# A change to a kernel

A Trainium2 kernel in raw Bass. Each change is traced through the code before it is run; then its result is given, and at the end why.

## The inputs

From the reference program:

~~~python
D_MODEL = 2048
BATCH = 1
SEQ = 256
DEPTH = 2
HEAD_DIM = 128
N_SLOTS = D_MODEL // HEAD_DIM
N_EVEN = (DEPTH + 1) // 2
N_ODD = DEPTH // 2
NSA_HEADS = 8
NSA_GROUPS = 2
NSA_HPG = NSA_HEADS // NSA_GROUPS
CMP_BLOCK = 32
CMP_STRIDE = 16
CMP_HIDDEN = 256
SEL_BLOCK = 64
SEL_TOP_N = 16
WINDOW = 512
MLA_HEADS = 8
MLA_Q_RANK = 512
MLA_KV_RANK = 256
MLA_NOPE = 128
MLA_ROPE = 64
MLA_V = 128
DSA_HEADS = 16
DSA_KV_HEADS = 4
IDX_HEADS = 16
IDX_DIM = 64
IDX_ROPE = 32
DSA_TOPK_MAX = 256
REL_BUCKETS = 32
REL_MAX_DIST = 128
FFN_HIDDEN = 4096
CONV_WIDTH = 3
ROPE_THETA = 10000.0
EPS = 1e-6
Q_BLOCK = 128
NEG = -1e30
FORCE = 1e9
EVEN_COLS = NSA_HEADS * HEAD_DIM + 6 * NSA_GROUPS * HEAD_DIM + 3 * NSA_HEADS + MLA_Q_RANK + MLA_KV_RANK + MLA_ROPE
EVEN_OUT = NSA_HEADS * HEAD_DIM + MLA_HEADS * MLA_V
ODD_COLS = DSA_HEADS * HEAD_DIM + 2 * DSA_KV_HEADS * HEAD_DIM + IDX_HEADS * IDX_DIM + IDX_DIM + IDX_HEADS
ODD_OUT = DSA_HEADS * HEAD_DIM
~~~

The reference program's inputs, by name, type and shape:

~~~text
x: float32 [1, 256, 2048]
c: float32 [1, 2048]
rel_bias: float32 [32, 16]
ada_w: float32 [2, 2, 2048, 6144]
ada_b: float32 [2, 2, 6144]
norm_g: float32 [2, 2, 2048]
ev_w_in: float32 [1, 2048, 3416]
ev_w_out: float32 [1, 2048, 2048]
nsa_qk_g: float32 [1, 2, 128]
cmp_pe: float32 [1, 2, 32, 128]
cmp_w1: float32 [1, 2, 4096, 256]
cmp_b1: float32 [1, 2, 256]
cmp_w2: float32 [1, 2, 256, 128]
cmp_b2: float32 [1, 2, 128]
mla_q_norm_g: float32 [1, 512]
mla_kv_norm_g: float32 [1, 256]
mla_w_uq: float32 [1, 512, 1536]
mla_w_ukv: float32 [1, 256, 2048]
mla_nope_g: float32 [1, 2, 128]
mla_rope_g: float32 [1, 2, 64]
od_w_in: float32 [1, 2048, 4176]
od_w_out: float32 [1, 2048, 2048]
dsa_qk_g: float32 [1, 2, 128]
ffn_w_up: float32 [2, 2048, 8192]
ffn_conv_w: float32 [2, 3, 8192]
ffn_conv_b: float32 [2, 8192]
ffn_w_down: float32 [2, 4096, 2048]
~~~

## The kernel

This version passes the check below. Parts that the changes do not touch are left out, as marked.

~~~python
import math
from contextlib import ExitStack, contextmanager
import numpy as np
import concourse.bass as bass
from concourse import mybir
F32 = mybir.dt.float32
F32R = mybir.dt.float32r
ALU = mybir.AluOpType
ACT = mybir.ActivationFunctionType
AX_X = mybir.AxisListType.X
P = 128
D = 2048
S = 256
ST = S // P
KT = D // P
HD = 128
# ... lines 17 to 23 stand in the diff
NCMP = S // CMP_STRIDE - 1
FFN = 4096
FT = FFN // P
# ... lines 27 to 39 left out
NB = 512
UK = 1
LATENT = E_COLS - E_GATE
EV_BLOCKS = ((E_KV, NB), (E_KV + NB, NB), (E_KV + 2 * NB, NB), (E_GATE, LATENT // 2), (E_GATE + LATENT // 2, LATENT // 2), (0, NB), (NB, NB))
# ... lines 44 to 48 left out
RING = 8
UNIT = UK * NB
ROWS = {}
# ... lines 52 to 101 left out
        self.handle, self.n = handle, 0
class Lane:
    def __init__(self, eng):
        self.eng, self.last = eng, None
    def done(self, ins, sig):
        ins.then_inc(sig.handle, 1)
        sig.n = sig.n + 1
        self.last = (sig, sig.n)
    def after(self):
        if self.last is not None:
            self.eng.wait_ge(self.last[0].handle, self.last[1])
    @contextmanager
    def loop(self, start, end, per, tail):
        base = {s: s.n for s in per}
        assert base[tail] > 0
        self.after()
        with self.eng.Fori(start, end) as i:
            for s, k in per.items():
                s.n = base[s] + (i - start) * k
            self.last = (tail, tail.n)
            yield i
        for s, k in per.items():
            s.n = base[s] + k * (end - start)
        self.last = (tail, tail.n)
# ... lines 126 to 128 left out
    at, native, plan, skipped = 0, 0, {}, {}
# ... lines 130 to 144 left out
def trunk_program(nc, x, c, rel_bias, ada_w, ada_b, norm_g, ev_w_in, ev_w_out, nsa_qk_g, cmp_pe, cmp_w1, cmp_b1,
# ... lines 146 to 148 left out
    PLAN, SKIPPED = weight_plan()
    MIX, MIX_LATE = even_middle()
    assert len(MIX + MIX_LATE) == PLAN["ev_out"] - PLAN["ev_mid"]
    def mix_end(*unit):
        return PLAN["ev_mid"] + (MIX + MIX_LATE).index(unit) + 1
    def nth(name, u, k):
        return UK * (PLAN[name] + u - SKIPPED[name]) + k + 1
    PAIRS_BEFORE = {(0, "in"): 0, (1, "in"): 8, (1, "out"): 16, (2, "in"): 32, (3, "in"): 40, (3, "out"): 48}
    GATE_SUMS = (0, 2, 3, 5, 6)
    ctx = ExitStack()
    with ctx:
        def sb(name, shape, dt=F32):
            return ctx.enter_context(nc.sbuf_tensor(name, shape, dt))
        def sem(name):
            return ctx.enter_context(nc.semaphore(name))
# ... lines 164 to 172 stand in the diff
        ring_hi = sb("ring_hi", [P, RING, UNIT], F32R)
        with nc.sbuf_tensor("ring", [P, RING, UNIT], F32) as ring:
            pass
        ring_lo = sb("ring_lo", [P, RING, UNIT], F32R)
        con = sb("con", [P, C_COLS])
        prm = sb("prm", [P, PRM])
        ropeg = sb("ropeg", [P, 2 * ROPE])
        ones = sb("ones", [P, P])
        cs = sb("cs", [P, KT])
        cs_now = sb("cs_now", [P, 6])
        cw_now = sb("cw_now", [P, 2, 4, 2, 4])
        modc = sb("modc", [P, 2, KT])
        xst = sb("xst", [P, 4, ST])
        st = sb("st", [P, 64])
        nmx = sb("nmx", [P, 3, 2])
        sm = sb("sm", [P, 3, 2])
        rw = sb("rw", [P, 3, 2])
        cbias = sb("cbias", [P, ST, NCMP, NSA_H])
        gs = sb("gs", [P, 3])
# ... lines 192 to 197 stand in the diff
        wide, side, kT, kpT, qT, knT, qpT, L, PT = layout(
            ("wide", [P, NORMED], F32),
            ("side", [P, 7168], F32),
            ("kT", [P, 4, S], F32), ("kpT", [ROPE, S], F32), ("qT", [P, 2, S], F32), ("knT", [P, S], F32),
            ("qpT", [ROPE, S], F32),
            ("L", [P, 4, 3 * P], F32),
            ("PT", [P, 2, 3 * P], F32))
        _, first_ring = layout(("below_first_ring", [P, NORMED + 7168], F32), ("first_ring", [P, 2, D], F32))
        _, hT_hi = layout(("below_hT_hi", [P, SPLIT], F32), ("hT_hi", [P, KT, S], F32R))
        actF, = layout(("actF", [P, FT * S], F32))
# ... lines 208 to 218 stand in the diff
        valid = con[:, C_VALID:C_VALID + ST]
        ev = wide[:, 0:ST * E_COLS].rearrange("p (t n) -> p t n", t=ST)
        od = wide[:, 0:ST * O_COLS].rearrange("p (t n) -> p t n", t=ST)
# ... lines 222 to 239 left out
        quarters = hT[:, 0:2, :]
# ... lines 241 to 245 left out
        isc = side[:, 1792:1792 + 384]
        iwk = side[:, 2176:2176 + 384]
        _, selm, ident_r = layout(("below_selm", [P, NORMED + 2560], F32), ("selm", [P, 3 * P], F32R),
# ... lines 249 to 259 stand in the diff
        x_in = sem("x_in")
        rows_in = sem("rows_in")
        c_in, buckets_in = sem("c_in"), sem("buckets_in")
        landed = [sem(f"landed{s}") for s in range(RING)]
# ... lines 264 to 266 left out
        unit_used = sig("unit_used")
        dve_s = sig("dve_s")
        ada_used = sig("ada_used")
        acc_clear = sig("acc_clear")
        sums_done, sums_row, cols_done = sig("sums_done"), sig("sums_row"), sig("cols_done")
        hi_ok, lo_ok = sig("hi_ok"), sig("lo_ok")
        h_hi, h_lo = sig("h_hi"), sig("h_lo")
        prm_T = sig("prm_T")
        prm_ok = sig("prm_ok")
        cs_ok, ones_ok = sig("cs_ok"), sig("ones_ok")
        modc_ok = sig("modc_ok")
        xsq, xsd, xn_ok, xn_act = sig("xsq"), sig("xsd"), sig("xn_ok"), sig("xn_act")
        xT = sig("xT")
        hT_act, hT_dve = sig("hT_act"), sig("hT_dve")
# ... lines 281 to 286 stand in the diff
        (ev_sq, ev_var, ev_nrm, gates_raw, gates_ok, ek_T, ek_ok, flat_ok, hid_ok, kc_T, kc_sq, kc_var, kc_ok, kcT_ok,
         vc_ok, mla_out, mla_sq, mla_var, mla_nrm) = (sig(n) for n in (
             "ev_sq", "ev_var", "ev_nrm", "gates_raw", "gates_ok", "ek_T", "ek_ok", "flat_ok", "hid_ok", "kc_T", "kc_sq",
             "kc_var", "kc_ok", "kcT_ok", "vc_ok", "mla_out", "mla_sq", "mla_var", "mla_nrm"))
        (od_sq, od_var, od_nrm, dk_T, dk_ok, irope, ik_T, ik_ok, iq_T, iq_ok, idx_mm, irel, isum) = (sig(n) for n in (
            "od_sq", "od_var", "od_nrm", "dk_T", "dk_ok", "irope", "ik_T", "ik_ok", "iq_T", "iq_ok", "idx_mm", "irel", "isum"))
        sel_ok, ident_ok = sig("sel_ok"), sig("ident_ok")
        quarter_ok, fold_mm = sig("quarter_ok"), sig("fold_mm")
        bias_mm, bias_ok = sig("bias_mm"), sig("bias_ok")
        block = ctx.enter_context(nc.Block())
        def wsrc(w, k0, kn, c0, n):
            return w[k0 * P:(k0 + kn) * P, c0:c0 + n] if isinstance(c0, int) else w[k0 * P:(k0 + kn) * P, bass.ds(c0, n)]
        n_params = [0]
        STAGE_IN = ("ev_in", "up0", "od_in", "up1")
        FIRST_MOD, DIRECT = 2 * KT, 4
# ... lines 302 to 304 left out
        MOD_PASS = ([], GATE4 + TWO, [], GATE4)
# ... lines 306 to 310 left out
            return FIRST_MOD + 3 * KT * n
        def first_used(n):
            return first_mod(n) - DIRECT
# ... lines 314 to 320 stand in the diff
            return aring[:, m % 2, :], ada_landed[m % 2], FIRST_MOD // 4 + (m - FIRST_MOD) // 2
        CLEARED = (2, 5, 8, 11, 12)
        EV_MEANS = ((0, 8), (8, 14), (16, 24), (24, 32))
        def gate_cols(n, j):
            if n == 1:
                return hT[:, 2 * j:2 * j + 2, :].rearrange("p k s -> p (k s)")
            return acc[:, 2, j * NB:(j + 1) * NB]
# ... lines 328 to 393 left out
        def _(sp):
# ... lines 395 to 415 left out
            for dst, src in ((con[:, :], k_con), (fold4, k_fold),
# ... lines 417 to 419 left out
                sp.dma_start(dst, src).then_inc(params_in, 16)
            sp.dma_start(x_sb[:, :, :], x.rearrange("o (t p) n -> p (o t) n", p=P)).then_inc(x_in, 16)
            def unit(idx, u, src, dst):
                if not (isinstance(idx, int) and idx < RING):
                    sp.wait_ge(unit_used.handle, idx - (RING - 1))
                sp.dma_start(dst, src).then_inc(landed[u % RING], 16)
            def matrix(first, w, units, c0, n, idx_extra=0):
                for u in range(units):
                    g = first + u
                    src = wsrc(w, u * UK, UK, c0, n).rearrange("(k p) n -> p k n", p=P)
                    dst = ring[:, g % RING, 0:UK * n].rearrange("p (k n) -> p k n", k=UK)
# ... lines 431 to 468 left out
            for b in range(4):
                sp.wait_ge(res_out.handle, 3 * 4 + b + 1)
                sp.dma_start(out.rearrange("o (t p) n -> p (o t) n", p=P)[:, :, b * NB:(b + 1) * NB],
                             x_sb[:, :, b * NB:(b + 1) * NB]).then_inc(out_stored, 16)
            sp.wait_ge(out_stored, 64)
        @block.gpsimd
        def _(pool):
# ... lines 476 to 484 left out
            def load(m, n, t, k, extra=0):
                slot, landed_, _ = mod_slot(m)
                slots = 4 if m < FIRST_MOD else 2
                if not (isinstance(extra, int) and m < slots):
                    pool.wait_ge(ada_used.handle, extra + (m - slots + 1) - (DIRECT if m >= FIRST_MOD else 0))
# ... lines 490 to 538 left out
        def pe_attention(pe, lane, att, product, in_front):
# ... lines 540 to 615 left out
            def values(n):
                kind, h = units[n]
                q = qh[n]
                first, last = n in att.first_of, n in att.last_of
# ... lines 620 to 662 left out
        def _(pe):
            lane = Lane(pe)
            def wait_unit(u, extra=0):
                pe.wait_ge(landed[u % RING], extra * (16 // RING) + 16 * (u // RING + 1))
# ... lines 667 to 679 left out
            def bias_bank(b):
                nc.tensor.matmul(ps[:, b, :].rearrange("p (s h) -> p s h", h=SLOTS), ident,
                                 causal[:, b * 32:(b + 1) * 32].unsqueeze(2).broadcast_to([P, 32, SLOTS]), start=True, stop=False,
                                 skip_group_check=True)
# ... lines 684 to 695 left out
            def column_sums(n):
                pe.wait_ge(ones_ok.handle, 1)
                for t in range(2):
                    pe.wait_ge(ada_used.handle, first_used(n) - 1 + t)
# ... lines 700 to 702 left out
                if n == 0:
                    pe.wait_ge(cs_ok.handle, 1)
                    for m in range(FIRST_MOD - DIRECT, FIRST_MOD):
# ... lines 706 to 708 left out
                        for j in range(4):
                            ins = nc.tensor.matmul(ps[32 * j:32 * j + 1, sums_bank(n) + t, :], cs[:, k:k + 1], slot[:, j * NB:(j + 1) * NB],
                                                   start=False, stop=k == KT - 1)
                lane.done(ins, sums_done)
            def column_turn(n):
                pe.wait_ge(sums_row.handle, n + 1)
                for t in range(2):
                    for j in range(4):
                        ins = nc.tensor.transpose(ps[:, sums_bank(n) + t, j * P:(j + 1) * P], mrow[:, t, j * P:(j + 1) * P], ident)
                lane.done(ins, cols_done)
            def normed(n, banks):
                for b in banks:
                    if n == 0:
                        pe.wait_ge(xn_ok.handle, 2 * (b // 2 + 1))
                    else:
                        pe.wait_ge(xn_ok.handle, 2 + 6 * n + (1, 2, 4, 6)[b // 2])
                        if b < 4:
# ... lines 726 to 732 stand in the diff
                        for t in range(ST):
                            ins = nc.tensor.transpose(ps[:, turn_bank(n, b), k * S + t * P:k * S + (t + 1) * P],
                                                      xn[:, t, (2 * b + k) * P:(2 * b + k + 1) * P], ident)
                    lane.done(ins, xT)
            def parts_of(hi, lo):
                return tuple((lambda k, t, x=x: x[:, k, t * P:(t + 1) * P]) for x in (hi, lo))
            def parts_of_heads(att):
                return (lambda k, t: head_hi(att, att.kt.index(k), t)), (lambda k, t: hT_lo[:, k, t * P:(t + 1) * P])
            h_parts, act_parts = parts_of(hT_hi, hT_lo), parts_of(act_hi, act_lo)
            def rows_block(name, first, units, n, bank, left, extra=0, pairs_before=None, part=None):
                for u in range(*(part or (0, units))):
                    g = PLAN[name] + first + u
                    if pairs_before is not None:
                        pe.wait_ge(h_lo.handle, pairs_before + u // 2 + 1)
                    w_hi, w_lo = (r[:, g % RING, 0:UK * n].rearrange("p (k n) -> p k n", k=UK)
                                  for r in (ring_hi, ring_lo))
                    for k in range(UK):
                        start, stop = u == 0 and k == 0, u == units - 1 and k == UK - 1
                        pe.wait_ge(hi_ok.handle, extra * UK + nth(name, first + u, k))
                        for t in range(ST):
                            o = ps[:, bank + t, 0:n]
                            hi, lo = (x(u * UK + k, t) for x in left)
                            nc.tensor.matmul(o, hi, w_hi[:, k, :], start=start, stop=False)
                            nc.tensor.matmul(o, lo, w_hi[:, k, :], start=False, stop=False)
                        pe.wait_ge(lo_ok.handle, extra * UK + nth(name, first + u, k))
# ... lines 758 to 760 left out
            def gate_rows(n, js=range(4)):
                pe.wait_ge(ada_used.handle, first_used(n) + GATE_UNITS[n])
# ... lines 763 to 773 left out
            def head_product(name, att, left):
                def product(q, b):
                    kt, at, start, stop = att.kt[q], 2 * q + b, q == 0, q == KT - 1
                    w_hi, w_lo = (x[:, (PLAN[name] + at) % RING, :] for x in (ring_hi, ring_lo))
                    pe.wait_ge(hi_ok.handle, nth(name, at, 0))
                    for t in range(ST):
                        hi, lo = (x(kt, t) for x in left)
                        nc.tensor.matmul(ps[:, 2 * b + t, :], hi, w_hi, start=start, stop=False)
                        nc.tensor.matmul(ps[:, 2 * b + t, :], lo, w_hi, start=False, stop=False)
                    pe.wait_ge(lo_ok.handle, nth(name, at, 0))
# ... lines 784 to 792 left out
            def heads_out(name, n, att):
# ... lines 794 to 804 left out
                rows_block(name, 3 * KT, KT, NB, 0, left, part=(7, 12))
                column_turn(n + 1)
                rows_block(name, 3 * KT, KT, NB, 0, left, part=(12, KT))
                keep_warm(n)
            def down(name, n):
                rows_block(name, 0, FT, NB, 0, act_parts, pairs_before=PAIRS_BEFORE[n, "out"])
                pe.wait_ge(up_pair.handle, 32 * (n // 2 + 1))
                gate_rows(n)
                rows_block(name, FT, FT, NB, 2, act_parts)
                for b in range(2):
                    pe.wait_ge(res_out.handle, 4 * n + 1 + b)
                    if b == 0 or n == 3:
                        rows_block(name, FT * (2 + b), FT, NB, 2 * b, act_parts)
                    else:
                        pe.wait_ge(gate_ok.handle, 4 * (n + 1))
                        column_sums(n + 1)
                        rows_block(name, FT * (2 + b), FT, NB, 2 * b, act_parts, part=(0, 6))
                        column_turn(n + 1)
                        rows_block(name, FT * (2 + b), FT, NB, 2 * b, act_parts, part=(6, FT))
# ... lines 824 to 855 stand in the diff
            def even_in():
                def beside(i):
                    if i == 30:
# ... lines 859 to 864 left out
                        lane.done(ins, ek_T)
                    if i == 76:
# ... lines 867 to 872 left out
                        lane.done(ins, ek_T)
# ... lines 874 to 890 left out
            def even_mixer():
# ... lines 892 to 903 left out
                def mix(units):
                    for kind, a, u in units:
# ... lines 906 to 922 left out
                        else:
                            w = ring[:, g % RING, :].rearrange("p (k n) -> p k n", k=UK)
                            first, tiles = (0, Q_RANK // P) if a < 3 else (12, KV_RANK // P)
                            for k in range(UK):
                                kt = u * UK + k
# ... lines 928 to 950 left out
            def odd_in():
# ... lines 952 to 964 left out
                def beside(i):
# ... lines 966 to 979 left out
                    if i == 112:
# ... lines 981 to 986 left out
                        lane.done(ins, dk_T)
                for part in ((0, 2), (2, 4), (4, KT)):
                    rows_block("od_in", 0, KT, NB, 0, h_parts, pairs_before=PAIRS_BEFORE[2, "in"], part=part)
                    if part[0] < 4:
                        normed(2, (6 + part[0] // 2,))
# ... lines 992 to 1003 left out
                heads_out("od_out", 2, ODA)
            for n in range(4):
                normed(n, range(3))
# ... lines 1007 to 1013 stand in the diff
                elif n == 2:
                    odd_in()
# ... lines 1016 to 1022 stand in the diff
            lane = Lane(act)
            def run(sig_, out_, in_, f, chain=False, **kw):
                if chain:
                    lane.after()
                ins = nc.scalar.activation(out_, in_, f, **kw)
                if sig_ is not None:
                    lane.done(ins, sig_)
            def x_squares(b, scratch=sgate, half=None):
                for t in range(ST):
# ... lines 1032 to 1035 left out
                    run(xsq, scratch[:, 0:2, :].rearrange("p b s -> p (b s)"), x_sb[:, t, b * NB:(b + 1) * NB], ACT.Square, chain=True,
                        scale=D ** -0.5, accum_out=xst[:, b, t:t + 1])
# ... lines 1038 to 1041 left out
            run(cs_ok, cs[:, :], cs[:, :], ACT.Silu)
            act.wait_ge(x_in, 16)
            for b in range(4):
                x_squares(b, hT)
            x_norm(0)
            act.wait_ge(xsd.handle, 2)
            for b in range(4):
                cols = slice(b * NB, (b + 1) * NB)
                for t in range(ST):
                    run(xn_ok, xn[:, t, cols], x_sb[:, t, cols], ACT.Copy, scale=xst[:, 0, t:t + 1])
            for i, b in enumerate(BIAS_BANKS):
                act.wait_ge(bias_mm.handle, i + 1)
                run(bias_ok, bias[:, :, b * 32:(b + 1) * 32], ps[:, b, :].rearrange("p (s h) -> p h s", h=SLOTS), ACT.Copy)
            def high(name, u, extra=0, w=UNIT):
                g = PLAN[name] + u
                act.wait_ge(landed[g % RING], extra * (16 // RING) + 16 * (g // RING + 1))
                for k in range(UK):
                    part = slice(k * w // UK, (k + 1) * w // UK)
                    run(hi_ok, ring_hi[:, g % RING, part], ring[:, g % RING, part], ACT.Copy)
            def highs(name, u0, u1, extra=0, w=UNIT):
                for u in range(u0, u1):
# ... lines 1063 to 1069 stand in the diff
                else:
                    x_squares(3, half=n)
                    x_norm(n)
                    act.wait_ge(xsd.handle, 2 * n + 2)
                    for b in range(2):
                        cols = slice(b * NB, (b + 1) * NB)
                        run(xn_act, xn[:, 1, cols], x_sb[:, 1, cols], ACT.Copy, scale=xst[:, 0, 1:2])
                act.wait_ge(modc_ok.handle, 2 * (n + 1))
                for b in range(8):
                    if b % 2 == 0:
                        act.wait_ge(xT.handle, 8 * n + b + 1)
                        for k in range(2):
                            kt = 2 * b + k
                            run(hT_act, hT[:, kt, :], ps[:, turn_bank(n, b), k * S:(k + 1) * S], ACT.Identity,
                                bias=modc[:, 0, kt:kt + 1], scale=modc[:, 1, kt:kt + 1])
                        act.wait_ge(hT_act.handle, hT_act.n)
                    else:
                        act.wait_ge(hT_dve.handle, 8 * n + b + 1)
                    run(h_hi, hT_hi[:, 2 * b:2 * b + 2, :], hT[:, 2 * b:2 * b + 2, :], ACT.Copy)
                    if b == 3 and n > 0:
                        highs(STAGE_IN[n], 4, AHEAD)
# ... lines 1091 to 1111 left out
            def down(name, n, next_name):
                units = FT
                for u in range(units // 2):
                    act.wait_ge(up_pair.handle, 32 * (n // 2) + turns_for(u))
                    run(h_hi, act_hi[:, 2 * u:2 * u + 2, :], act_pair(u), ACT.Copy)
# ... lines 1117 to 1123 stand in the diff
                    run(None, root[:, :], ones[:, 0:1], ACT.Sqrt)
                highs(name, units + AHEAD, units + AHEAD + 10)
                for b in range(3):
# ... lines 1127 to 1137 left out
            def squares(sig_, col, src, width):
                run(sig_, scr[:, 0:width], src, ACT.Square, chain=True, scale=width ** -0.5, accum_out=st[:, col:col + 1])
            def attention(att, name, in_front):
# ... lines 1141 to 1157 left out
                def exps(n):
                    kind, h = units[n]
                    act.wait_ge(att.l_ok.handle, n + 1)
                    for t, off, nk in ((1, 0, S), (0, S, P)):
                        if kind == "cmp":
                            off, nk = t * NCMP, NCMP
                        run(att.p_ok if t == 0 else None, L[:, n % 4, off:off + nk], L[:, n % 4, off:off + nk], ACT.Exp, scale=-1.0,
                            bias=nmx[:, n % 3, t:t + 1], accum_out=sm[:, n % 3, t:t + 1])
# ... lines 1166 to 1174 left out
                def rounded(n):
                    q = head_at(att, n, LAG + 2)
                    if q is not None:
                        act.wait_ge(att.o_ok.handle, n - LAG - 1)
                        raw = hT[:, att.kt[q], :]
# ... lines 1180 to 1195 left out
            def even_in():
                def blk(j):
                    c0, n = EV_BLOCKS[j]
                    act.wait_ge(unit_used.handle, PLAN["ev_in"] + KT * (j + 1))
                    for t in range(ST):
                        run(proj_out if t == 1 else None, ev[:, t, c0:c0 + n], ps[:, 2 * (j % 2) + t, 0:n], ACT.Copy)
                def head_squares(c0, heads, col):
                    for t in range(ST):
                        lane.after()
                        for h in range(heads):
                            run(ev_sq, side[:, 3584 + h * HD:3584 + (h + 1) * HD], ev[:, t, c0 + h * HD:c0 + (h + 1) * HD], ACT.Square,
                                scale=HD ** -0.5, accum_out=st[:, col + heads * t + h:col + heads * t + h + 1])
# ... lines 1208 to 1235 left out
            def even_mixer():
# ... lines 1237 to 1250 left out
                def hidden(a):
                    act.wait_ge(fold_mm.handle, a + 1)
                    for hc in range(2):
                        col = ROWS["b1"][0] + 2 * a + hc
                        run(hid_ok, hid[:, a, hc, :], ps[:, 7, (2 * a + hc) * 32:(2 * a + hc) * 32 + NSA_G * NCMP], ACT.Gelu_apprx_tanh,
                            bias=prm[:, col:col + 1])
                def quarter(a):
                    act.wait_ge(unit_used.handle, mix_end("cmp", a, 15))
                    run(quarter_ok, quarters[:, a, :], ps[:, 4 + a, 0:CMP_HID], ACT.Copy)
                def mla_evict(b):
                    act.wait_ge(unit_used.handle, mix_end("mla", b, 3 if b < 3 else 1))
# ... lines 1262 to 1306 left out
            def odd_in():
                def blk(j):
                    c0, n = OD_BLOCKS[j]
                    act.wait_ge(unit_used.handle, PLAN["od_in"] + KT * (j + 1))
                    for t in range(ST):
                        run(proj_out if t == 1 else None, od[:, t, c0:c0 + n], ps[:, 2 * (j % 2) + t, 0:n], ACT.Copy)
                    if j in OD_NORMED:
                        lane.after()
                        for t in range(ST):
                            for h in range(4):
                                col = 8 * OD_NORMED.index(j) + 4 * t + h
                                run(od_sq, squared[:, 4 * t + h, :], od[:, t, c0 + h * HD:c0 + (h + 1) * HD], ACT.Square,
                                    scale=HD ** -0.5, accum_out=st[:, col:col + 1])
# ... lines 1320 to 1333 left out
                for i in range(AHEAD, len(OD_BLOCKS) * KT):
# ... lines 1335 to 1338 left out
                    if at == 0 and 0 <= p <= IDX_H // 2:
                        if p == 0:
                            act.wait_ge(ik_T.handle, 1)
                            run(ik_ok, ikT, ps[:, 6, 0:S], ACT.Copy)
# ... lines 1343 to 1351 left out
                    if i == 118:
                        act.wait_ge(dk_T.handle, 1)
                        for j in range(DSA_KV):
                            run(dk_ok, dsa_kT[:, :, j * HD:(j + 1) * HD],
                                ps[:, 4 + j // 2, (j % 2) * S:(j % 2 + 1) * S].rearrange("p (t s) -> p t s", t=ST), ACT.Copy,
# ... lines 1357 to 1386 stand in the diff
                act.wait_ge(unit_used.handle, PLAN[name] + 16 * KT)
            highs("ev_in", 0, AHEAD)
            for n in range(4):
                normed(n)
# ... lines 1391 to 1398 left out
                else:
                    up(f"up{n // 2}", n // 2)
                    down(f"down{n // 2}", n, "od_in" if n == 1 else None)
        @block.vector
        def _(dve):
            lane = Lane(dve)
            v = nc.vector
            def put(ins, sig_=None):
                lane.done(ins, sig_ if sig_ is not None else dve_s)
            def mod_unit(m, t, col, extra=0):
                slot, landed_, before = mod_slot(m)
                dve.wait_ge(landed_, extra * (4 if m < FIRST_MOD else 8) + 16 * (before + 1))
# ... lines 1411 to 1441 left out
            def loop_unit(n, j, i):
                t, _, k = MOD_PASS[n][j]
# ... lines 1444 to 1460 left out
            def normed(n):
                if n == 0:
                    squares_sum(n)
                dve.wait_ge(xsq.handle, 9 * n + 8)
                lane.after()
                put(v.tensor_tensor(xst[:, 0, :], xst[:, 0, :], xst[:, 3, :], ALU.add), xsd)
                dve.wait_ge(xsq.handle, 9 * n + 9)
                put(v.reciprocal(xst[:, 0, :], xst[:, 0, :]), xsd)
                if n == 0:
                    return
                lane.after()
                for b in range(4):
                    for t in range(ST if b >= 2 else 1):
                        cols = slice(b * NB, (b + 1) * NB)
                        put(v.tensor_scalar(xn[:, t, cols], x_sb[:, t, cols], xst[:, 0, t:t + 1], None, ALU.mult), xn_ok)
            def low(name, u, extra=0, w=UNIT):
                g = (PLAN[name] + u) % RING
                for k in range(UK):
                    part = slice(k * w // UK, (k + 1) * w // UK)
                    dve.wait_ge(hi_ok.handle, extra * UK + nth(name, u, k))
# ... lines 1481 to 1490 left out
            def columns(n):
                dve.wait_ge(cols_done.handle, n + 1)
                shift, scale = (ps[:, sums_bank(n) + t, :].rearrange("p (b g r) -> p g b r", b=4, g=4)[:, :, :, 0] for t in range(2))
# ... lines 1494 to 1497 left out
            def modulate(n):
# ... lines 1499 to 1501 left out
                before = PAIRS_BEFORE[n, "in"]
                for b in range(1, 8, 2):
                    dve.wait_ge(xT.handle, 8 * n + b + 1)
                    for k in range(2):
                        kt = 2 * b + k
# ... lines 1507 to 1516 left out
            def residual(name, n, units, b):
# ... lines 1518 to 1520 left out
                dve.wait_ge(unit_used.handle, PLAN[name] + units * (2 if heads and b == 0 else b + 1))
# ... lines 1522 to 1548 left out
            def down(name, n, next_name):
                before, units = PAIRS_BEFORE[n, "out"], FT
                for u in range(units // 2):
                    low_pair(before + u, act_lo[:, 2 * u:2 * u + 2, :], act_pair(u), act_hi[:, 2 * u:2 * u + 2, :])
# ... lines 1553 to 1560 stand in the diff
                def more(u0, u1):
                    for u in range(u0, u1):
                        low(name, u)
# ... lines 1564 to 1643 left out
            def even_in():
                H2 = ROPE // 2
                def flat_keys():
                    dve.wait_ge(ek_T.handle, 1)
                    for a in range(2):
                        for g in range(NSA_G):
                            for hh in range(2):
                                src = ps[:, 6 + a, g * S + 16 * hh:g * S + 16 * hh + 240].rearrange("p (j l) -> p j l", l=16)
                                dst = flat[:, a, 16 * hh:16 * hh + 16, g * NCMP:(g + 1) * NCMP].rearrange("p l j -> p j l")
# ... lines 1653 to 1748 left out
            def odd_in():
# ... lines 1750 to 1804 left out
                for i in range(AHEAD, len(OD_BLOCKS) * KT):
# ... lines 1806 to 1824 left out
                    if i == 109:
                        lane.after()
                        put(v.tensor_scalar(selm[:, :], iwk, TAKEN / 2, NEG, ALU.is_gt, ALU.mult), sel_ok)
                    if i >= 74 and (i - 74) % KT == 0:
                        mean_squares(OD_NORMED[(i - 74) // KT])
                    if i >= 80 and (i - 80) % KT == 0:
                        scale_block(OD_NORMED[(i - 80) // KT])
# ... lines 1832 to 1851 stand in the diff
                cw4 = prm[:, CW_COL + f * 6 * FT:CW_COL + (f + 1) * 6 * FT].rearrange("p (j g t) -> p j g t", j=3, g=2)
                cb3 = prm[:, CB_COL + f * 2 * FT:CB_COL + (f + 1) * 2 * FT].rearrange("p (g t) -> p g t", g=2)
                sums_cleared(n)
                def four(i, step, at):
                    return slice(at, at + 4) if isinstance(i, int) else bass.ds(i * step + at, 4)
                def one_pass(i):
                    loop_cs(n, i)
                    j = 0
                    for s in range(2):
                        first = isinstance(i, int) and s == 0
                        put(v.tensor_copy(cw_now[:, s, 0:3, :, :], cw4[:, :, :, four(i, 8, 4 * s)]), cw_ok)
                        put(v.tensor_copy(cw_now[:, s, 3, :, :], cb3[:, :, four(i, 8, 4 * s)]), cw_ok)
# ... lines 1864 to 1878 stand in the diff
            lows("ev_in", 0, AHEAD)
            for n in range(4):
                if n > 0:
                    normed(n)
# ... lines 1883 to 1891 left out
                else:
                    up(f"up{n // 2}", n // 2)
# ... lines 1894 to 1907 left out
~~~

## The check

Each version is built for the chip and then run in the instruction-level simulator with its race detector on. The run must end, and the outputs must be finite and agree with the reference within bounds. A version can fail by a data race, a semaphore race, a deadlock, NaN or inf, wrong values, a read of memory that it has not written, or a refusal by the build. The simulator fills memory that was never written with NaN and refuses most reads of bytes that still belong to an earlier tile.

## Change 1, to the kernel above

~~~diff
--- before.py
+++ after.py
@@ -17,7 +17,7 @@
 NSA_H, NSA_G, MLA_H, DSA_H, DSA_KV = 8, 2, 8, 16, 4
 Q_RANK, KV_RANK, ROPE = 512, 256, 64
 IDX_H, IDX_D, IDX_ROPE = 16, 64, 32
-BANK_TURNS = (0, 2, 1, 3)
+TILE_AT = (4, 7, 10, 13)
 BIAS_BANKS = (4, 5, 6, 7, 2, 0, 1, 3)
 TOPK = min(256, S // 4)
 CMP_BLOCK, CMP_STRIDE, CMP_HID = 32, 16, 256
@@ -164,9 +164,6 @@
         def sig(name):
             return Signal(sem(name))
         x_sb = sb("x_sb", [P, ST, D])
-        with nc.sbuf_tensor("hT", [P, KT, S], F32) as hT:
-            pass
-        hT_lo = sb("hT_lo", [P, KT, S], F32R)
         bias = sb("bias", [P, SLOTS, S])
         acc = sb("acc", [P, 3, D])
         aring = sb("aring", [P, 2, D])
@@ -192,6 +189,13 @@
         root = sb("root", [P, 1])
         NORMED = ST * O_COLS
         SPLIT = NORMED + ST * D
+        APART = KT * S + SPLIT
+        SPAN = APART + KT * S
+        with nc.sbuf_tensor("hT", [P, KT, S], F32) as hT:
+            pass
+        with nc.sbuf_tensor("hT_span", [P, SPAN], F32R) as hT_span:
+            pass
+        hT_lo = sb("hT_lo", [P, KT, S], F32R)
         def layout(*tensors):
             with ExitStack() as region:
                 return [region.enter_context(nc.sbuf_tensor(*t)) for t in tensors]
@@ -208,11 +212,11 @@
         wide_r, side_r = layout(("wide_r", [P, NORMED], F32R), ("side_r", [P, 7168], F32R))
         act_lo, _, act_hi = layout(("act_lo", [P, FT, S], F32R), ("below_act_hi", [P, NORMED - FT * S], F32),
                                    ("act_hi", [P, FT, S], F32R))
-        _, cbuf, sgate, rtmp, mrow = layout(("below_cbuf", [P, SPLIT + KT * S], F32),
+        _, cbuf, sgate, rtmp = layout(("below_cbuf", [P, SPLIT + KT * S], F32),
                                       ("cbuf", [P, 2, 2, S], F32),
-                                      ("sgate", [P, 2, S], F32),
-                                      ("rtmp", [P, 2, NB], F32),
-                                      ("mrow", [P, 2, NB], F32))
+                                      ("sgate", [P, 4, S], F32),
+                                      ("rtmp", [P, 2, NB], F32))
+        mrow = cbuf[:, :, :, :].rearrange("p b g s -> p b (g s)")
         ps = ctx.enter_context(nc.psum_tensor("ps", [P, 8, 512], F32))
         ident = con[:, C_ID:C_ID + P]
         causal = con[:, C_CAUSAL:C_CAUSAL + S]
@@ -249,11 +253,13 @@
                                   ("ident_r", [P, P], F32R))
         m8 = side[:, 3072:3088].rearrange("p (t n) -> p t n", t=ST)
         scr = side[:, 3072:7168]
+        def hT_halves(kt):
+            return bass.AP(tensor=hT_span, offset=kt * S, ap=[[SPAN, P], [APART, 2], [1, S]])
         msq = PT[:, :, :].rearrange("p b (k n) -> p (b k) n", k=3)
         def act_pair(u):
             return actF[:, 2 * u * S:(2 * u + 2) * S].rearrange("p (f s) -> p f s", f=2)
         def turns_for(u):
-            return 4 * (u // 2) + 3 + u % 2
+            return 4 * (u // 2) + 2 + 2 * (u % 2)
         squared = cbuf[:, :, :, :].rearrange("p b g (k n) -> p (b g k) n", k=2)
         mean_q, mean_k = (st[:, 0:48].rearrange("p (t n) -> p t n", t=ST)[:, :, c0:c1] for c0, c1 in ((0, 16), (16, 24)))
         params_in = sem("params_in")
@@ -281,6 +287,7 @@
         proj_out = sig("proj_out")
         gate_red, gate_ok = sig("gate_red"), sig("gate_ok")
         res_out, res_half = sig("res_out"), sig("res_half")
+        up_cross, up_raw = sig("up_cross"), sig("up_raw")
         up_conv, up_silu, up_pair = sig("up_conv"), sig("up_silu"), sig("up_pair")
         cw_ok, gconv = sig("cw_ok"), sig("gconv")
         tbl_clear, cb_mm, cb_ok = sig("tbl_clear"), sig("cb_mm"), sig("cb_ok")
@@ -314,7 +321,7 @@
         def sums_bank(n):
             return 2 if n == 0 else 6
         def turn_bank(n, b):
-            return 4 + b % 4 if n == 0 else (4, 5, 6, 7, 2, 3, 4, 5)[b]
+            return 4 + b % 4 if n != 2 else (4, 5, 6, 7, 2, 3, 4, 5)[b]
         def mod_slot(m):
             if m < FIRST_MOD:
                 return (aring[:, m % 4, :] if m % 4 < 2 else first_ring[:, m % 4 - 2, :]), ada_landed[m % 4], m // 4
@@ -726,7 +733,7 @@
                             pe.wait_ge(xn_act.handle, 2 * (n - 1) + b // 2 + 1)
                     if b == (3 if n == 0 else 2):
                         pe.wait_ge(modc_ok.handle, 2 * (n + 1))
-                    again = 4 if n == 0 else 6
+                    again = 6 if n == 2 else 4
                     if b >= again:
                         pe.wait_ge((hT_act if b % 2 == 0 else hT_dve).handle, 8 * n + 2 * ((b - again) // 2 + 1))
                     for k in range(2):
@@ -824,32 +831,27 @@
                         keep_warm(n)
             def up(name, f):
                 def one_pass(i):
-                    for s in range(2):
-                        if f > 0 or not isinstance(i, int):
-                            pe.wait_ge(up_pair.handle, i * 8 + (32 * f + 4 * s - 4))
-                        for gv in range(2):
-                            for u in range(KT):
-                                at = 2 * KT * s + KT * gv + u
-                                g = PLAN[name] + at
-                                if isinstance(i, int) and at in (2, 4):
-                                    normed(2 * f + 1, (5 + at // 2,))
-                                if isinstance(i, int) and at < KT:
-                                    pe.wait_ge(h_lo.handle, PAIRS_BEFORE[2 * f + 1, "in"] + u // 2 + 1)
-                                w_hi, w_lo = (r[:, g % RING, :].rearrange("p (k n) -> p k n", k=UK) for r in (ring_hi, ring_lo))
-                                for k in range(UK):
-                                    kt = u * UK + k
-                                    o = [ps[:, 4 * s + 2 * gv + q // 2, (q % 2) * S:(q % 2 + 1) * S] for q in range(4)]
-                                    pe.wait_ge(hi_ok.handle, i * (4 * KT) + nth(name, at, k))
-                                    for q in range(4):
-                                        hi = w_hi[:, k, q * P:(q + 1) * P]
-                                        start = u == 0 and k == 0 and q % 2 == 0
-                                        nc.tensor.matmul(o[q], hi, hT_hi[:, kt, :], start=start, stop=False, skip_group_check=True)
-                                        nc.tensor.matmul(o[q], hi, hT_lo[:, kt, :], start=False, stop=False, skip_group_check=True)
-                                    pe.wait_ge(lo_ok.handle, i * (4 * KT) + nth(name, at, k))
-                                    for q in range(4):
-                                        ins = nc.tensor.matmul(o[q], w_lo[:, k, q * P:(q + 1) * P], hT_hi[:, kt, :], start=False,
-                                                               stop=u == KT - 1, skip_group_check=True)
-                                lane.done(ins, unit_used)
+                    for ph in range(4):
+                        gv = ph % 2
+                        for u in range(KT):
+                            at = KT * ph + u
+                            g = PLAN[name] + at
+                            if isinstance(i, int) and at in (1, 2, 4, 6):
+                                normed(2 * f + 1, (4 + (1, 2, 4, 6).index(at),))
+                            if isinstance(i, int) and at < KT:
+                                pe.wait_ge(h_lo.handle, PAIRS_BEFORE[2 * f + 1, "in"] + u // 2 + 1)
+                            w_hi, w_lo = (r[:, g % RING, :] for r in (ring_hi, ring_lo))
+                            pe.wait_ge(hi_ok.handle, i * (4 * KT) + nth(name, at, 0))
+                            for q in range(4):
+                                if u == 0 and (f > 0 or ph >= 2 or not isinstance(i, int)):
+                                    pe.wait_ge(up_raw.handle, i * 16 + (64 * f + 4 * (ph - 2) + q + 1))
+                                nc.tensor.matmul(ps[:, 4 * gv + q, :].rearrange("p (h s) -> p h s", h=2), w_hi[:, q * P:(q + 1) * P], hT_halves(u),
+                                                 start=u == 0, stop=False, skip_group_check=True)
+                            pe.wait_ge(lo_ok.handle, i * (4 * KT) + nth(name, at, 0))
+                            for q in range(4):
+                                ins = nc.tensor.matmul(ps[:, 4 * gv + q, S:2 * S], w_lo[:, q * P:(q + 1) * P], hT_hi[:, u, :],
+                                                       start=False, stop=u == KT - 1, skip_group_check=True)
+                            lane.done(ins, unit_used)
                 one_pass(0)
                 with lane.loop(1, 4, {unit_used: 4 * KT}, unit_used) as i:
                     one_pass(i)
@@ -1007,7 +1009,7 @@
                 if n == 0:
                     column_sums(n)
                     column_turn(n)
-                normed(n, range(3, 8 if n == 0 else 6))
+                normed(n, range(3, (8, 4, 6, 4)[n]))
                 if n == 0:
                     even_in()
                     even_mixer()
@@ -1016,7 +1018,7 @@
                     odd_mixer()
                 else:
                     up(f"up{n // 2}", n // 2)
-                    pe.wait_ge(up_pair.handle, 32 * (n // 2) + 28)
+                    pe.wait_ge(up_raw.handle, 64 * (n // 2) + 60)
                     down(f"down{n // 2}", n)
         @block.scalar
         def _(act):
@@ -1063,7 +1065,7 @@
                     high(name, u, extra, w)
             def sums_copy(n):
                 act.wait_ge(sums_done.handle, n + 1)
-                run(sums_row, mrow[:, :, :], ps[:, sums_bank(n):sums_bank(n) + 2, :], ACT.Copy)
+                run(sums_row, mrow, ps[:, sums_bank(n):sums_bank(n) + 2, :], ACT.Copy)
             def normed(n):
                 if n == 0:
                     sums_copy(n)
@@ -1117,7 +1119,9 @@
                     if 2 * u >= AHEAD:
                         highs(name, 2 * u, 2 * u + 2)
                     if u % 2 == 1 and u < 8:
-                        up_tile(n // 2, 28 + u // 2, u // 2, 1)
+                        up_copy(n // 2, 4, 0, u // 2)
+                    if u in (2, 4, 6, 8):
+                        up_center(n // 2, 4, 0, u // 2 - 1)
                 highs(name, units, units + AHEAD)
                 gate_copies(n, 1)
                 if n < 3:
@@ -1357,30 +1361,40 @@
                                 scale=prm[:, ROWS["dsa_g"][0] + 1:ROWS["dsa_g"][0] + 2])
                 run(None, root[:, :], ones[:, 0:1], ACT.Exp)
                 blk(len(OD_BLOCKS) - 1)
-            def up_tile(f, before, r, s, extra=0):
-                q, b = BANK_TURNS[r], r % 2
-                if not (isinstance(extra, int) and f == 0 and before < 2):
-                    act.wait_ge(up_pair.handle, extra + (32 * f + before - 1))
-                for gv in range(2):
-                    run(up_conv if gv == 1 else None, cbuf[:, b, gv, :],
-                        ps[:, 4 * s + 2 * gv + q // 2, (q % 2) * S:(q % 2 + 1) * S], ACT.Identity,
-                        bias=cw_now[:, s, 3, gv, q:q + 1], scale=cw_now[:, s, 2, gv, q:q + 1])
-                act.wait_ge(gconv.handle, extra + (32 * f + before + 1))
-                run(up_silu, sgate[:, b, :], cbuf[:, b, 0, :], ACT.Silu)
+            def up_copy(f, i, ph, r):
+                gv, s = (ph - 1) % 2, (ph - 1) // 2
+                at = 4 * s + r
+                act.wait_ge(unit_used.handle, i * (4 * KT) + (PLAN[f"up{f}"] + KT * ph))
+                if gv == 1 and r >= 2:
+                    act.wait_ge(up_pair.handle, i * 8 + (32 * f + at - 1))
+                if gv == 0 and r < 2 and (f > 0 or s > 0 or not isinstance(i, int)):
+                    act.wait_ge(up_pair.handle, i * 8 + (32 * f + at - 1))
+                run(up_cross, cbuf[:, r % 2, 1, :], ps[:, 4 * gv + r, S:2 * S], ACT.Copy)
+            def up_center(f, i, ph, r):
+                gv, s, b = (ph - 1) % 2, (ph - 1) // 2, r % 2
+                act.wait_ge(up_raw.handle, i * 16 + (64 * f + 4 * (ph - 1) + r + 1))
+                run(up_conv, cbuf[:, b, 0, :], cbuf[:, b, 1, :], ACT.Identity,
+                    bias=cw_now[:, s % 2, 3, gv, r:r + 1], scale=cw_now[:, s % 2, 2, gv, r:r + 1])
+            def up_gate(f, i, ph, r):
+                act.wait_ge(gconv.handle, i * 8 + (32 * f + 4 * ((ph - 1) // 2) + r + 1))
+                run(up_silu, sgate[:, r, :], cbuf[:, r % 2, 0, :], ACT.Silu)
             def up(name, f):
                 def one_pass(i):
-                    for s in range(2):
-                        first = isinstance(i, int) and s == 0
-                        for u in range(2 * KT):
+                    for ph in range(4):
+                        first = isinstance(i, int) and ph == 0
+                        for u in range(KT):
                             if not (first and u < AHEAD):
-                                high(name, 2 * KT * s + u, i * (4 * KT))
-                            if not first and u % 8 == 5:
-                                if u == 5:
-                                    act.wait_ge(cw_ok.handle, i * 4 + (16 * f + 2 * s))
-                                    act.wait_ge(unit_used.handle, i * (4 * KT) + (PLAN[name] + 2 * KT * s))
-                                up_tile(f, 4 * s - 4 + u // 8, u // 8, 1 - s, i * 8)
+                                high(name, KT * ph + u, i * (4 * KT))
+                            if not first and u in TILE_AT:
+                                if u == TILE_AT[0]:
+                                    act.wait_ge(cw_ok.handle, i * 4 + (16 * f + 2 * ((ph - 1) // 2 + 1)))
+                                up_copy(f, i, ph, TILE_AT.index(u))
+                            if not first and u - 1 in TILE_AT:
+                                up_center(f, i, ph, TILE_AT.index(u - 1))
+                            if not first and u - 2 in TILE_AT and ph % 2 == 1:
+                                up_gate(f, i, ph, TILE_AT.index(u - 2))
                 one_pass(0)
-                with lane.loop(1, 4, {hi_ok: 4 * KT * UK, up_conv: 8, up_silu: 8}, hi_ok) as i:
+                with lane.loop(1, 4, {hi_ok: 4 * KT * UK, up_cross: 16, up_conv: 16, up_silu: 8}, hi_ok) as i:
                     one_pass(i)
                 highs(f"down{f}", 0, AHEAD)
                 act.wait_ge(cw_ok.handle, 16 * (f + 1))
@@ -1553,8 +1567,10 @@
                     if 2 * u >= AHEAD:
                         lows(name, 2 * u, 2 * u + 2)
                     if u % 2 == 1 and u < 8:
-                        q = BANK_TURNS[u // 2]
-                        up_tile(n // 2, 28 + u // 2, u // 2, 1, actF[:, (28 + q) * S:(29 + q) * S])
+                        up_sum(n // 2, 4, 0, u // 2)
+                    if u in (2, 4, 6, 8):
+                        r = u // 2 - 1
+                        up_taps(n // 2, 4, 0, r, actF[:, (28 + r) * S:(29 + r) * S])
                     if n == 1 and u in (9, 11, 13, 15):
                         rest_unit(n)
                 late = len(MOD_REST[n]) - rest_at[n] + (EARLY_GATE if n == 1 else 0)
@@ -1832,20 +1848,23 @@
                     if i in OD_ADA:
                         rest_unit(2)
                 scale_block(OD_NORMED[-1])
-            def up_tile(f, before, r, s, dst, extra=0):
-                q, b = BANK_TURNS[r], r % 2
-                dve.wait_ge(up_conv.handle, extra + (32 * f + before + 1))
-                for gv in range(2):
-                    for tap in range(2):
-                        d = tap + 1
-                        u = ps[:, 4 * s + 2 * gv + q // 2, (q % 2) * S:(q % 2 + 1) * S - d]
-                        cb = cbuf[:, b, gv, d:S]
-                        lane.after()
-                        put(v.scalar_tensor_tensor(cb, u, cw_now[:, s, 1 - tap, gv, q:q + 1], cb, ALU.mult, ALU.add),
-                            gconv if (gv == 0 and tap == 1) else None)
-                dve.wait_ge(up_silu.handle, extra + (32 * f + before + 1))
-                lane.after()
-                put(v.tensor_tensor(dst, sgate[:, b, :], cbuf[:, b, 1, :], ALU.mult), up_pair)
+            def up_sum(f, i, ph, r):
+                dve.wait_ge(up_cross.handle, i * 16 + (64 * f + 4 * (ph - 1) + r + 1))
+                raw = cbuf[:, r % 2, 1, :]
+                put(v.tensor_tensor(raw, ps[:, 4 * ((ph - 1) % 2) + r, 0:S], raw, ALU.add), up_raw)
+            def up_taps(f, i, ph, r, dst):
+                gv, s, b = (ph - 1) % 2, (ph - 1) // 2, r % 2
+                dve.wait_ge(up_conv.handle, i * 16 + (64 * f + 4 * (ph - 1) + r + 1))
+                for tap in range(2):
+                    d = tap + 1
+                    cb = cbuf[:, b, 0, d:S]
+                    lane.after()
+                    put(v.scalar_tensor_tensor(cb, cbuf[:, b, 1, 0:S - d], cw_now[:, s % 2, 1 - tap, gv, r:r + 1], cb, ALU.mult, ALU.add),
+                        gconv if gv == 0 and tap == 1 else None)
+                if gv == 1:
+                    dve.wait_ge(up_silu.handle, i * 8 + (32 * f + 4 * s + r + 1))
+                    lane.after()
+                    put(v.tensor_tensor(dst, sgate[:, r, :], cbuf[:, b, 0, :], ALU.mult), up_pair)
             def up(name, f):
                 n = 2 * f + 1
                 per = len(MOD_PASS[n])
@@ -1864,15 +1883,20 @@
                         for u in range(2 * KT):
                             if not (first and u < AHEAD):
                                 low(name, 2 * KT * s + u, i * (4 * KT))
-                            if not first and u % 8 == 5:
-                                at = 4 * s - 4 + BANK_TURNS[u // 8]
-                                dst = actF[:, at * S:(at + 1) * S] if isinstance(i, int) else actF[:, bass.ds(i * (8 * S) + at * S, S)]
-                                up_tile(f, 4 * s - 4 + u // 8, u // 8, 1 - s, dst, i * 8)
+                            ph, w = 2 * s + u // KT, u % KT
+                            if not (isinstance(i, int) and ph == 0):
+                                if w in TILE_AT:
+                                    up_sum(f, i, ph, TILE_AT.index(w))
+                                if w - 1 in TILE_AT:
+                                    r = TILE_AT.index(w - 1)
+                                    at = 4 * ((ph - 1) // 2) + r
+                                    dst = actF[:, at * S:(at + 1) * S] if isinstance(i, int) else actF[:, bass.ds(i * (8 * S) + at * S, S)]
+                                    up_taps(f, i, ph, r, dst)
                             if u % 8 == 1 and due(u // 8, 4, per // 2):
                                 loop_unit(n, j, i)
                                 j += 1
                 one_pass(0)
-                with lane.loop(1, 4, {dve_s: (2 if n < 3 else 1) + 8 * 3, cw_ok: 4, gconv: 8, up_pair: 8, lo_ok: 4 * KT * UK, ada_used: per}, lo_ok) as i:
+                with lane.loop(1, 4, {dve_s: (2 if n < 3 else 1) + 8 * 3, cw_ok: 4, gconv: 8, up_raw: 16, up_pair: 8, lo_ok: 4 * KT * UK, ada_used: per}, lo_ok) as i:
                     one_pass(i)
                 lows(f"down{f}", 0, AHEAD)
             first_sums()
~~~

### Trace

**Step 1. The hunks in order.**
- `TILE_AT = (4, 7, 10, 13)` replaces `BANK_TURNS`.
- `hT`/`hT_lo` move behind `root`. A released `hT_span` [P, SPAN] F32R is added at the same base.
- `mrow` becomes a view of `cbuf`, `sgate` grows to 4 slots, and `rtmp` shifts up by 512 words.
- `hT_halves` is added and `turns_for` altered. New signals are `up_cross` and `up_raw`.
- `turn_bank` and `again` now treat only n = 2 specially.
- PE `up` has four phases of 16 units, with one 512-column matmul over both halves. The normed ranges become (8, 4, 6, 4), and the wait before `down` is on `up_raw`.
- ACT: `up_copy`, `up_center`, `up_gate`. DVE: `up_sum`, `up_taps`. The loop counts and the tails in `down` change with them.

**Step 2. Does `hT_halves` address `hT_lo` and `hT_hi`?** O_COLS is 4176, so NORMED = 8352, SPLIT = 12448, APART = 16544 and SPAN = 20640. `hT_lo` takes the base that `hT` and `hT_span` released. Each `layout` starts 4096 words later, so `hT_hi` lies at 4096 + 12448 = 16544 = APART. The access is [[20640,128],[16544,2],[1,256]]: the later step is below one row and below the 32768 at which the Trainium skill's SBUF page reports a 16-bit failure. For kt = 15, the last word is 3840 + 16544 + 255 = 20639, inside the row. It streams 512 columns, the limit, into one 2 KiB bank.

**Step 3. Space.** The old largest layout is wide + side + kT..PT = 15520 + 4608 = 20128 words. The cbuf layout was 20128 and is now 16544 + 1024 + 1024 + 1024 = 19616. The peak is unchanged. The span needs 20640 words, against 4096 + 20128 behind the same base. It fits.

**Step 4. Arithmetic in PSUM.** Half 0 receives w_hi·lo and half 1 receives w_hi·hi. The second matmul adds w_lo·hi to `S:2*S`. `start=u == 0` clears and writes the whole bank, so later adds find set bits. `up_sum` adds half 0 to the copied half 1, giving the same three products. It has one PSUM input, which is legal. Half 0 never sees a `stop`, but the Trainium skill says `last_mm` has no observable effect, and group checking is skipped.

**Step 5. Bank reuse in `up`.** Phase ph writes banks 4·(ph%2)+q. The readers take `(ph - 1) % 2`, the other four. For i = 0, ph = 2, q = 0 the wait is `up_raw` ≥ 1, the first sum. For i = 2, ph = 1, q = 3 it is 32 − 4 + 4 = 32, after item 31 (i = 1, ph = 0 starts at item 12, and i = 2, ph = 0 gives 28..31, which read phase 3). That is the right item. For f = 1, i = 0, ph = 0 it is 57..60, already met. `up_sum` waits on `up_cross`, so `up_raw` also covers the ACT read. `up_copy` waits on `unit_used` = PLAN + 64i + 16ph, the end of the phase it reads.

**Step 6. First pass against the transposes.** For n = 1, b = 0..7 use banks 4,5,6,7,4,5,6,7. b = 4 waits `hT_act` ≥ 8n+2, b = 5 `hT_dve` ≥ 8n+2, b = 6 and 7 ≥ 8n+4: the evictions of b−4. Phase 0 uses banks 0..3. Phase 1 takes 4..7 only after `h_lo` pair 8 was awaited at u = 15. Banks 0..3 held the residual; the norm behind `xn_ok` needs all of those sums.

Can the later transposes lock up? b = 5 is issued after units 0 and 1, which need pair 1. b = 7 comes after units 0..5, which need pairs 1..3. DVE must issue those lows before waiting for b = 5 and b = 7 respectively. The low-pair lines of `modulate` are left out. If pairs b−1 and b follow each odd b, the order holds; a lag that puts the needed lows behind those waits would be a deadlock, and the printed lines show none.

**Step 7. The tail into `down`.** Banks 0..3 are last read as items 56..59 of the 64, and PE waits for 60. Banks 4..7 are freed by the `up_pair` 32 wait before `gate_rows`. `turns_for` gives 2, 4, 6, ..., 32 = 2u+2, matching in-order tiles. `act_hi` overlays `hT_hi` from u = 8; ACT has by then waited for all 256 up units in `up_copy(…, 4, 0, …)` at u = 1.

**Step 8. `cbuf` slots.** Gate r < 2 waits `up_pair` to at−1, the product of tile at−2, the last user. Gate r = 2 is copied at u = 10, after `up_gate(0)` at u = 6 waited on `gconv`. Value r < 2 follows `up_gate(3)` at u = 15, which waited on the gconv of r = 3. Value r ≥ 2 waits on tile at−2; in `down`, r = 2 waits for 29, made by DVE at u = 2, before ACT's u = 5. The silu read of `cbuf[b, 0]` precedes the next centre through FIFO ACT, `up_cross`, then `up_raw`.

**Step 9. `sgate` and `cw_now`.** The gates of a group start after copies whose waits cover all earlier products: r = 1 waits for 4s, tiles through 4s−1. So four slots suffice. `cw_now[0]` serves phases 1 and 2, slot 1 serves phase 3 and the next phase 0. DVE rewrites slot 1 at the start of s = 1, after phase 0's taps at w = 14. The `cw_ok` waits for ph 0..3 are 4i, 4i+2, 4i+2, 4i+4 (plus 16f), each the right writes.

**Step 10. Loop counts.** ACT: 16 copies, 16 centres, 8 silus. DVE: 16 sums, 32 taps of which 8 signal `gconv`, leaving 24 = 8·3 in `dve_s`, and 8 products. The last DVE signal in a pass is the low of unit 63, so the tail `lo_ok` is right. ACT's pass ends in `up_gate` while its tail is `hi_ok`, but no `lane.after` in these helpers depends on it.

**Step 11. Progress in the loop.** ACT at u = 5 needs the DVE sum at w = 4, whose low needs only high 4. DVE at w = 5 needs the centre of u = 5. ACT at u = 6 needs `gconv` of w = 5. Value products need silus of the preceding phase. The chain always points backward.

**Step 12. Moved `mrow` and `rtmp`.** `mrow` at 16544..17568 overlays kpT, qT and knT. ACT writes it after `sums_done`, behind the attention matmuls. In `down`, PE has already waited for all 32 products. Its reader reaches `modc_ok` through `cols_done`, and ACT waits on that before the next `cbuf` write. `rtmp` now reaches 256 words into PT; the heads residual waits on `unit_used` of 2·units, after attention. The operands of `keep_warm` are left out.

**Step 13. RAW on DVE.** The first tap reads `cbuf[b, 1]`, written by `up_sum`; `lane.after()` stands before each tap and the product.

**Step 14. Weighing.** No printed line yields a fault. The riskiest new access is the two-half read through `hT_span`, closed by APART = KT·S + SPLIT and the `h_lo` waits. What remains is the unseen order in `modulate` and the builder's treatment of the alias. The forecast is that the version passes.

Verdict before the run: it passes the check (chance of passing: 76 in 100).

### Result

The version read memory that it had not written, or went out of bounds.

~~~text
RuntimeError: Attempt to read data for sbuf tensor hT_span (id: 30) accessed memory that's potentially conflicting with
  - hT_lo (line 161, 
~~~

## Trying a fix

The message refuses a read through `hT_span` (its id is 30) because bytes it touches belong to `hT_lo`. Line 161 is given for `hT_lo`: the `return` of helper `sb`, where it was allocated; the rest is cut. `hT_halves` reads words 0..4095 and 16544..20639 under `hT_span`, but nothing writes under that name: the parts are written as `hT_lo` and `hT_hi`. Matching addresses do not transfer ownership. The line naming `tensor=hT_span` set it off. Its second half has the same slip with `hT_hi`. Producers and reader must share one tensor, so both parts become views of `hT_span`, which leaves the 512-column matmul alone. A live `hT_room` must still hold the first 4096 words, or later layouts move down. `mrow` already shares `cbuf` with its writer.

~~~diff
--- before.py
+++ after.py
@@ -196,5 +196,6 @@
         with nc.sbuf_tensor("hT_span", [P, SPAN], F32R) as hT_span:
             pass
-        hT_lo = sb("hT_lo", [P, KT, S], F32R)
+        hT_room = sb("hT_room", [P, KT, S], F32R)
+        hT_lo = hT_span[:, 0:KT * S].rearrange("p (k s) -> p k s", k=KT)
         def layout(*tensors):
             with ExitStack() as region:
@@ -208,5 +209,5 @@
             ("PT", [P, 2, 3 * P], F32))
         _, first_ring = layout(("below_first_ring", [P, NORMED + 7168], F32), ("first_ring", [P, 2, D], F32))
-        _, hT_hi = layout(("below_hT_hi", [P, SPLIT], F32), ("hT_hi", [P, KT, S], F32R))
+        hT_hi = hT_span[:, APART:SPAN].rearrange("p (k s) -> p k s", k=KT)
         actF, = layout(("actF", [P, FT * S], F32))
         wide_r, side_r = layout(("wide_r", [P, NORMED], F32R), ("side_r", [P, 7168], F32R))
~~~

Every write and read that names `hT_lo` or `hT_hi` now goes through `hT_span`, at the same addresses and dtype, so the two-half read meets its own bytes. `hT_room` keeps the space total unchanged. Remaining risks: a left-out line that needs a tensor handle, a check that takes the whole range between the halves as read, and a later race or deadlock in `up` that this refusal hid. A pass is more likely than not. Chance of passing: 72 in 100.

The patched version passed the check.

The run confirms that giving the parts and the two-half read one name quiets the check; the program does the same as before, and the patched version was not run on a chip. The same words are read in the same order, and no wait or part of the change is given up. The two edits were tested together, so neither is proven alone. That the low parts are written as `hT_lo` rests on left-out lines.

## Why change 1 failed

The deciding rule comes from the check's text: the simulator "refuses most reads of bytes that still belong to an earlier tile", and the two runs show that this goes by the name under which bytes were written. Before the change, the products read `hT_hi` and `hT_lo` each under its own name. By the Trainium skill's SBUF page an operand is a start address with step/count pairs, so the objection shown is the simulator's.

On a chip. Only the checker objects to this; by the code and the pages no harm to the result on a chip follows (not run).

The trace in hindsight. Step 2 went wrong. It asked whether `hT_halves` reaches the right words, proved that, and closed. It assumed that matching addresses suffice and never asked who writes under the name in `bass.AP(tensor=hT_span, ...)`. In the printed lines `hT_span` appears only in a `with ...: pass` and in this read. With the check's sentence on earlier tiles, that was enough to suspect the read before the run.

Step 14 repeats the error by naming this the riskiest access and closing it with `APART` and the `h_lo` waits; neither bears on ownership. It did list the builder's treatment of the alias as a remaining risk, which is near the place but not a finding.

Step 9 is wrong on one detail. Gate r = 0 is written at u = 6, before the copy of r = 1 waits at u = 7. Its own copy has waited for tiles through 4s−2, which covers tile 4s−4, the last to read slot 0, so four slots still suffice.

The kernel before the change also has a released handle, `hT`, under `hT_lo`. For even b, ACT writes `hT[:, kt, :]` under that name before `hT[:, 2 * b:2 * b + 2, :]` is read; for odd b it waits on `hT_dve`, whose writes are not printed. The pass of the patched version bears out the order that step 6 had to leave open in `modulate`.

To carry over. When a change reads SBUF through a new handle laid over other tensors, check that the bytes were last written under that handle or views of it; correct offsets do not satisfy this simulator.
